# A change to a kernel

A Trainium2 kernel in raw Bass. Each change is traced through the code before it is run; then its result is given, and at the end why.

## The inputs

From the reference program:

~~~python
D_MODEL = 1024
BATCH = 1
SEQ = 256
DEPTH = 2
MLA_HEADS = 8
MLA_Q_LORA = 512
MLA_KV_LORA = 256
MLA_NOPE = 128
MLA_ROPE = 64
MLA_V = 128
ROPE_THETA = 10000.0
DIFF_HEADS = 8
DIFF_HEAD_DIM = 64
D_FF_DENSE = 2816
N_EXPERTS = 8
TOP_K = 2
D_FF_EXPERT = 3584
Q_BLOCK = 128
EPS = 1e-6
N_DENSE = (DEPTH + 1) // 2
N_MOE = DEPTH // 2
W_CQ = MLA_Q_LORA
W_CKV = MLA_KV_LORA
W_KR = MLA_ROPE
W_DQ = DIFF_HEADS * 2 * DIFF_HEAD_DIM
W_DK = DIFF_HEADS * 2 * DIFF_HEAD_DIM
W_DV = DIFF_HEADS * 2 * DIFF_HEAD_DIM
D_IN = W_CQ + W_CKV + W_KR + W_DQ + W_DK + W_DV
MLA_OUT = MLA_HEADS * MLA_V
DIFF_OUT = DIFF_HEADS * 2 * DIFF_HEAD_DIM
kernel_name = "hybrid_mla_diffattn_gated_moe_encoder"
~~~

The reference program's inputs, by name, type and shape:

~~~text
x: float32 [1, 256, 1024]
positions: int32 [1, 256]
attn_norm_g: float32 [2, 1024]
w_in: float32 [2, 1024, 3904]
w_gate: float32 [2, 1024, 2048]
mla_q_norm_g: float32 [2, 512]
mla_kv_norm_g: float32 [2, 256]
mla_w_uq: float32 [2, 512, 1536]
mla_w_ukv: float32 [2, 256, 2048]
mla_qn_nope_g: float32 [2, 128]
mla_qn_rope_g: float32 [2, 64]
mla_kn_nope_g: float32 [2, 128]
mla_kn_rope_g: float32 [2, 64]
diff_qn_g: float32 [2, 64]
diff_kn_g: float32 [2, 64]
diff_lam_q1: float32 [2, 64]
diff_lam_k1: float32 [2, 64]
diff_lam_q2: float32 [2, 64]
diff_lam_k2: float32 [2, 64]
diff_subln_g: float32 [2, 128]
w_branch_a: float32 [2, 1024, 1024]
w_branch_b: float32 [2, 1024, 1024]
w_out: float32 [2, 1024, 1024]
ffn_norm_g: float32 [2, 1024]
dense_w_gate: float32 [1, 1024, 2816]
dense_w_up: float32 [1, 1024, 2816]
dense_w_down: float32 [1, 2816, 1024]
moe_w_router: float32 [1, 1024, 8]
moe_w_gate: float32 [1, 8, 1024, 3584]
moe_w_up: float32 [1, 8, 1024, 3584]
moe_w_down: float32 [1, 8, 3584, 1024]
~~~

## The kernel

This version passes the check below. Parts that the changes do not touch are left out, as marked.

~~~python
from contextlib import ExitStack
import numpy as np
import concourse.bass as bass
from concourse import mybir
F32 = mybir.dt.float32
F32R = mybir.dt.float32r
BF16 = mybir.dt.bfloat16
U32 = mybir.dt.uint32
I32 = mybir.dt.int32
ALU = mybir.AluOpType
ACT = mybir.ActivationFunctionType
AX = mybir.AxisListType
P = 128
T = 256
TT = T // P
# ... lines 16 to 19 left out
QLB, KLB = 4, 2
ROPE = 64
# ... lines 22 to 35 left out
    at, n = {}, 0
    for name, width in parts:
        at[name] = (n, n + width)
# ... lines 39 to 58 left out
PRE = 2 * ATT_PIECES + len(DENSE)
PIECE = 2048
KV_WIDTH = KLB * P + ROPE
RAW, HIGH = 6, 4
def width(g):
    for l in range(DEPTH):
        if g - ATT_AT[l] in PIECES["kv"]:
            return 4 * KV_WIDTH
    return PIECE
# ... lines 68 to 167 left out
def bank_use(bank, k, rnd, e=0):
# ... lines 169 to 171 left out
def build(nc, x_rows, pos_row, pos_col, const, lam_vecs, w_pre, ffn_row, w_router, w_exp, out, h_rows, y_rows):
    with ExitStack() as ctx:
        def sem(name):
            return ctx.enter_context(nc.semaphore(name))
        def place(name, shape, at, dt=F32):
# ... lines 177 to 208 left out
        raw_at = [top[0] + n * 4 * PIECE for n in range(RAW)]
        raw = [keep(f"raw{n}", [PIECE]) for n in range(RAW)]
        low = [place(f"raw{n}_r", [PIECE], raw_at[n], F32R) for n in range(RAW)]
        high = [keep(f"hi{n}", [PIECE], F32R) for n in range(HIGH)]
# ... lines 213 to 253 left out
        w_raw = [place(f"w_raw{n}", [GRAN], at)[:] for n, at in enumerate(w_at)]
        w_low = [place(f"w_raw{n}_r", [GRAN], at, F32R)[:] for n, at in enumerate(w_at)]
        w_hi = [high[(PRE + n) % HIGH] for n in range(HIGH)] + [place(f"hi{4 + n}", [GRAN], base + (68 + 8 * n) * K, F32R) for n in range(HS - HIGH)]
# ... lines 257 to 265 left out
        S = place("S", [T], base + 102 * K, F32R)
        htok = place("htok", [TT, D], base + 104 * K)
        ranks = place("ranks", [2, P], base + 76 * K, BF16)
        herow = place("herow", [D], base + 104 * K)
        y_lo = place("y_lo", [D], base + 108 * K, F32R)
        zeros = place("zeros", [D], base + 108 * K)
        junk_r = place("junk_r", [D], base + 84 * K, BF16)
        ps = {b: ctx.enter_context(nc.psum_tensor(f"ps_{b}", [P, 2 * T], F32)) for b in BANKS}
# ... lines 274 to 280 stand in the diff
        piece_lo = sem("piece_lo")
        hi_used = sem("hi_used")
        piece_used = sem("piece_used")
        ident_in = sem("ident_in")
        x_in = [sem(f"x_in{n}") for n in range(3)]
        const_in = sem("const_in")
        blank_set = sem("blank_set")
# ... lines 288 to 297 left out
        h_hi_ready = sem("h_hi_ready")
        h_ready = sem("h_ready")
# ... lines 300 to 376 left out
        def zbuf(l, name):
            return zb[:, (l * len(CHUNKS) + CHUNKS.index("kv" if name == "kr" else name)) % 2]
        def zbuf_before(l, name):
# ... lines 380 to 383 left out
            return JOBS[i // len(CHUNKS), "KR" if before == "kv" else before + "b"]
        def table(which, k, t, n, half=slice(0, ROPE)):
            ap = tabs[:, which, k, t, half]
# ... lines 387 to 389 left out
        def h_count(l, which, blocks):
            return (2 * l + which) * DB + blocks
        def x_count(l, which):
            return {(0, 0): 0, (0, 1): 4, (1, 0): 8, (1, 1): 12}[l, which]
        block = ctx.enter_context(nc.Block())
        @block.sync
        def _(sp):
            a, b = CONST["ident"][0], CONST["gains"][1]
            sp.dma_start(cst[:, a:b], const[:, a:b]).then_inc(ident_in, 16)
            rows = x_rows.rearrange("(t p) d -> p t d", p=P)
# ... lines 400 to 415 stand in the diff
            for dst, src in ((lamv[:], lam_vecs), (posr[:], pos_row), (posc[:], pos_col)):
                sp.dma_start(dst, src).then_inc(pos_in, 16)
            for g in range(4, PRE):
                load(g)
            at = ATT_AT[1]
            sp.wait_ge(piece_used, at + 32)
            sp.dma_start(grow[:], ffn_row).then_inc(row_in, 16)
            sp.dma_start(wr[:], w_router).then_inc(row_in, 16)
            def fill(n, src):
                sp.dma_start(w_raw[n], src).then_inc(gran_full[n], 16)
            freed = [at + 32] * 4 + [at + 36, at + 37, at + 38] + [at + 40] * 4 + [at + 39, at + 40, at + 41]
            for n in range(WS):
                sp.wait_ge(piece_used, freed[n])
                fill(n, w_exp[n])
            sp.wait_ge(htok_ready, TT)
            sp.dma_start(h_rows.rearrange("(t p) d -> p t d", p=P), htok[:]).then_inc(rows_stored, 16)
            def one(arr, i):
                return arr[bass.ds(i, 1)].rearrange("a p n -> p (a n)")
            def refill(i, rnd):
                for n in range(WS):
                    sp.wait_ge(gran_done, along(n + 1 - WS, rnd, GRANS, i, WS))
                    fill(n, one(w_exp, i * WS + n))
            with sp.Fori(1, GRANS // WS) as i:
                refill(i, 0)
            sp.wait_ge(rounds_ready, 1)
            n = sp.value_load(nrnd[0:1, 0:1], min_val=1, max_val=MAX_ROUNDS)
            with sp.If(n > 1):
                with sp.Fori(1, n) as rnd:
                    with sp.Fori(0, GRANS // WS) as i:
                        refill(i, rnd)
                for half in range(2):
                    for t in range(TT):
                        sp.wait_ge(rows_out[t][half], MAX_ROUNDS)
            for half in range(2):
                for t in range(TT):
                    cols = slice(half * 512, (half + 1) * 512)
                    sp.wait_ge(rows_out[t][half], 1)
                    sp.dma_start(out[t * P:(t + 1) * P, cols], x_tok[:, t, cols]).then_inc(out_sent, 16)
            sp.wait_ge(out_sent, TT * 2 * 16)
        @block.tensor
        def _(pe):
# ... lines 457 to 475 left out
            def three(o, x_h, x_l, w_h, w_l, first, last):
                m = nc.tensor.matmul(o, x_h, w_h, start=first, stop=False)
# ... lines 478 to 480 left out
            def product(l, job, g, t, x, k0, nk, w, c0=0, pitch=None, first=False, last=False, ends=False):
                bank, n = JOBS[l, job]
                o = take(bank, n) if first else ps[bank]
                x_h, x_l = x
                for j in range(nk):
                    c = j * (pitch or w) + c0
                    cols = slice(t * P, (t + 1) * P)
                    m2, m = three(o[:, 0:w], x_h[:, k0 + j, cols], x_l[:, k0 + j, cols], high[g % HIGH][:, c:c + w],
                                  low[g % RAW][:, c:c + w], first and j == 0, last and j == nk - 1)
                if ends:
                    m2.then_inc(hi_used, 1)
                if last:
                    m.then_inc(full[bank], 1)
                    if ends:
                        release(piece_used)
                elif ends:
                    m.then_inc(piece_used, 1)
            def piece(g):
                pe.wait_ge(piece_lo, g + 1)
            def turn(l, job, srcs):
                bank, n = JOBS[l, job]
                o = take(bank, n)
                for b, src in enumerate(srcs):
# ... lines 504 to 515 left out
            def multiply_blank(n, ends=False):
                bank, _ = JOBS[0, "blank"]
                for i in range(n):
                    m = nc.tensor.matmul(ps[bank][:, 0:P], blank[:], blank[:], start=True, stop=True)
                    if ends and i == n - 2:
                        m.then_inc(full[bank], 1)
                if ends:
                    m.then_inc(free[bank], 1)
            def blocks_of(rows, blocks):
                return [rows[:, t, k * P:(k + 1) * P] for k in blocks for t in range(TT)]
            def turn_x(l, name, j):
                if l == 0 and name == "x":
                    pe.wait_ge(x_in[min(j, 2)], 16)
                elif j < 2:
                    pe.wait_ge(x_ready, x_count(l, 0 if name == "x" else 1) - 2)
                else:
                    pe.wait_ge(x_ready, x_count(l, 0 if name == "x" else 1))
                turn(l, f"{name}{j}", blocks_of(x_tok, (2 * j, 2 * j + 1)))
# ... lines 534 to 542 left out
                                     (mgT_hi, mgT_lo))
            def attention(l):
                at = ATT_AT[l]
                def proj(name, part, t, x=h):
                    g = at + PIECES[name][part]
                    if t == 0:
                        piece(g)
# ... lines 550 to 564 stand in the diff
                        piece(g)
                    product(l, f"{name}.{t}", g, t, lat, KLB, QLB, 512, first=True, last=True, ends=t == TT - 1)
                def key_value(name, c, t):
                    g = at + PIECES[name][0]
                    if c == 0 and t == 0:
                        piece(g)
                    product(l, f"{name}{c}.{t}", g, t, lat, 0, KLB, 512, c * 512, 1024, True, True,
# ... lines 572 to 575 left out
                def pair_scores(u):
# ... lines 577 to 579 left out
                    pair = [(v, open_(l, f"S{v}"), slice(64 * (v % 2), 64 * (v % 2) + 64)) for v in (u, u + 1)]
# ... lines 581 to 588 left out
                def scores(u):
                    d = u - HEADS
                    pe.wait_ge(operand, nth(OPERANDS, l, f"dk{d // 4}b"))
                    for c in range(2):
                        bank, _ = JOBS[l, f"E{d}.{c}"]
                        o = open_(l, f"E{d}.{c}")
                        r = slice(64 * c, 64 * c + 64)
# ... lines 596 to 606 left out
                def weigh(u):
# ... lines 608 to 613 left out
                    else:
                        d = u - HEADS
                        pe.wait_ge(value, nth(VALUES, l, f"dv{d // 4}.1"))
                        for q in range(TT):
                            for k in range(TT):
                                m = mm(o[:, q * P:(q + 1) * P], probT[:, u % 2, k, q * P:(q + 1) * P],
                                       blk(v_diff[:, k], d), k, TT)
# ... lines 621 to 638 stand in the diff
                proj("cq", 1, 0)
                proj("cq", 1, 1)
                proj("dq0", 0, 0)
                turn_z(l, "kv", "KV", (0, 1))
                proj("dq0", 0, 1)
                proj("dq0", 1, 0)
                turn_z(l, "cq", "cqa", (0, 1))
                turn_z(l, "cq", "cqb", (2, 3))
                proj("dq0", 1, 1)
                proj("dk0", 0, 0)
                proj("dk0", 0, 1)
                turn_z(l, "kr", "KR", (2,))
                proj("dk0", 1, 0)
                turn_z(l, "dq0", "dq0a", (0, 1))
                turn_z(l, "dq0", "dq0b", (2, 3))
                proj("dk0", 1, 1)
# ... lines 655 to 667 left out
                proj("dv0", 0, 0)
                turn_both("qn0")
                proj("dv0", 1, 0)
                turn_both("qr")
                proj("dv0", 0, 1)
                turn_both("kn0")
                proj("dv0", 1, 1)
# ... lines 675 to 680 left out
                def half(u, part):
                    name, t = beside[u - 1]
                    proj(name, part, t, rows_of.get(name, h))
# ... lines 684 to 704 left out
                proj("a1", 0, 0, oaT)
                proj("a1", 1, 0, oaT)
                proj("a1", 0, 1, oaT)
# ... lines 708 to 710 left out
                proj("a1", 1, 1, oaT)
# ... lines 712 to 714 left out
                proj("b0", 0, 0, obT)
                proj("b0", 0, 1, obT)
                pe.wait_ge(ob_ready, l * DB + DB)
                proj("b0", 1, 0, obT)
                proj("b0", 1, 1, obT)
                proj("b1", 0, 0, obT)
                proj("b1", 1, 0, obT)
                proj("b1", 0, 1, obT)
# ... lines 723 to 725 left out
                proj("b1", 1, 1, obT)
                def out_(part, c, t):
                    g = at + PIECES["o"][2 * part + c]
                    if t == 0:
                        piece(g)
                    product(l, f"o{c}.{t}", g, t, mgT, 4 * part, 4, 512, first=part == 0, last=part == 1,
                            ends=t == TT - 1)
# ... lines 733 to 744 left out
                turn_x(l, "f", 0)
                turn_x(l, "f", 1)
                out_(1, 1, 1)
            def dense(l):
                def in_(m, c, part, t):
                    g = DENSE_AT + DENSE.index((m, c, part))
                    if t == 0:
                        piece(g)
                    if c < FF_CHUNKS - 1:
                        product(l, f"ff{m}{c}.{t}", g, t, h, 4 * part, 4, 512, first=part == 0, last=part == 1,
                                ends=t == TT - 1)
                    else:
                        product(l, f"ff{m}{c}.{t}", g, t, h, 0, DB, 256, first=True, last=True, ends=t == TT - 1)
# ... lines 758 to 760 left out
                def down(c, part, cols, tiles):
                    g = DENSE_AT + DENSE.index(("d", c, part))
# ... lines 763 to 765 left out
                    for j in cols:
                        for t in tiles:
                            product(l, f"acc{j}.{t}", g, t, hidT, 2 * part, 2, 512, j * 512, D, c == 0 and part == 0,
                                    c == FF_CHUNKS - 1, j == 1 and t == TT - 1)
                pe.wait_ge(h_ready, h_count(l, 1, 4))
                for c in range(FF_CHUNKS - 1):
# ... lines 772 to 776 left out
                    if c == 0:
                        pe.wait_ge(h_ready, h_count(l, 1, DB))
# ... lines 779 to 847 left out
            def slot_columns(ready, value):
                pe.wait_ge(weights_ready, ready)
# ... lines 850 to 867 left out
            def experts(rnd):
# ... lines 869 to 877 left out
                def project(m_, s, e):
# ... lines 879 to 889 left out
                    m.then_inc(full[f"proj{m_}"], 1)
# ... lines 891 to 901 left out
                def down(s, k0, e):
# ... lines 903 to 908 left out
                    if isinstance(e, int) and e and c == EXP_CHUNKS - 1:
                        parts = [granule(k0 + half, e) for half in range(2)]
                        for b in range(2):
                            for f in range(4):
                                h, lo_ = parts[f // 2]
                                at_ = slice(f % 2 * D + b * 512, f % 2 * D + (b + 1) * 512)
# ... lines 915 to 921 left out
                    for half in range(2):
# ... lines 923 to 928 left out
                        for k, b in order:
                            f = half * 2 + k
                            at_ = slice(k * D + b * 512, k * D + (b + 1) * 512)
# ... lines 932 to 971 left out
                for half in range(2):
# ... lines 973 to 976 left out
                    for t, (bank, k) in enumerate(COMBINED[half]):
# ... lines 978 to 980 left out
            multiply_blank(5)
# ... lines 982 to 996 left out
        def _(act):
# ... lines 998 to 1004 left out
            A = nc.scalar.activation
            exp_ln = "natural_log_exp_and_others"
            def hi(g):
                if g >= PRE:
                    return
                act.wait_ge(piece_full[g % RAW], 16 * (g // RAW + 1))
                if g >= HIGH:
# ... lines 1012 to 1021 stand in the diff
                    k = 2 * j + b
                    A(hT_hi[:, k], o[:, b * T:(b + 1) * T], ACT.Identity,
                      scale=g_(l, "attn" if name == "x" else "ffn", k)).then_inc(h_hi_ready, 1)
            def roots(y, parts):
                act.drain()
                for total, dst, n, eps_ in parts:
                    A(dst, total, ACT.Ln, bias=eps_, scale=1.0 / n)
                act.drain()
                return A(y, y, ACT.Exp, scale=-0.5)
            def row_squares(l, which):
                if (l, which) == (0, 0):
                    for part in range(3):
                        act.wait_ge(x_in[part], 16)
                    act.wait_ge(eps_set, 1)
                else:
                    act.wait_ge(x_ready, x_count(l, which))
                n = 2 * l + which
                spare = junk_r if n == 2 * DEPTH - 1 else junk
                for t in range(TT):
                    act.drain()
                    A(spare[:], x_tok[:, t], ACT.Square, accum_out=ssx[:, n, t:t + 1])
                roots(rsx[:, n], [(ssx[:, n], rsx[:, n], D, eps[:, 0:1])]).then_inc(xs_ready, 1)
            def sums_of(l, *names):
                parts = []
                for name in names:
                    n = GROUP[name]
                    a, b = STAT[name]
                    first, per = KLB * P if name == "kr" else 0, (b - a) // TT
                    for t in range(TT):
                        o = of(l, f"{'kv' if name == 'kr' else name}.{t}")
                        c = slice(a + t * per, a + (t + 1) * per)
                        for i in range(per):
                            at = slice(first + i * n, first + (i + 1) * n)
                            A(junk[:, t * 512 + at.start:t * 512 + at.stop], o[:, at], ACT.Square,
                              accum_out=ss[:, c.start + i:c.start + i + 1])
                        parts.append((ss[:, c], ry[:, c], n,
                                      eps[:, 0:1] if name in FROM_LATENTS else epsx[:, 2 * l, t:t + 1]))
                act.wait_ge(rsx_ready, 2 * l + 1)
                roots(ry[:, STAT[names[0]][0]:STAT[names[-1]][1]], parts).then_inc(squared, 1)
            def squares(l, name, tiles=range(TT)):
# ... lines 1062 to 1064 left out
                for t in tiles:
                    o = of(l, f"{name}.{t}")
                    A(sq[:, t], o[:], ACT.Square).then_inc(sq_ready, 1)
            def roots_of(l, name):
# ... lines 1069 to 1072 left out
                parts = []
                for t in range(TT):
                    c = slice(a + t * per, a + (t + 1) * per)
                    parts.append((ss[:, c], ry[:, c], GROUP[name],
                                  eps[:, 0:1] if name in FROM_LATENTS else epsx[:, 2 * l, t:t + 1]))
                roots(ry[:, a:b], parts).then_inc(squared, 1)
            def turned_lat(l, job, at, n):
                o = of(l, job)
                for b in range(n):
                    i = at + b
                    gain = g_(l, "kv_lat", i) if i < KLB else g_(l, "q_lat", i - KLB)
                    A(lat_hi[:, i], o[:, b * T:(b + 1) * T], ACT.Identity, scale=gain).then_inc(lat_hi_ready, 1)
            def turned_op(l, z, tensor, gain=None, first=0):
                for j, half in enumerate("ab"):
                    o = of(l, z + half)
                    dst = two(tensor, (first + 2 * j) // 2)
                    if gain:
                        m = A(dst, o[:], ACT.Identity, scale=g_(l, gain))
                    else:
                        m = A(dst, o[:], ACT.Copy)
                    m.then_inc(operand, 1)
                    gave(l, z + half)
            def values(l, job, dst, t):
                o = of(l, job)
                if job[0] == "v":
                    m = A(dst, o[:], ACT.Copy)
                else:
                    m = A(dst, o[:], ACT.Identity, scale=rsx[:, 2 * l, t:t + 1])
                m.then_inc(value, 1)
                gave(l, job)
            def attention(l):
                at = ATT_AT[l]
                def exps(u):
                    if u < HEADS:
                        act.wait_ge(mla_max, l * HEADS + u + 1)
                        o = of(l, f"S{u}")
                        for q in range(TT):
                            n = 2 * (u % 2) + q
                            m = A(prob[:, u % 2, q], o[:, q * T:(q + 1) * T], ACT.Exp, bias=nmx[:, n:n + 1],
# ... lines 1112 to 1117 left out
                    for c in range(2):
                        for q in range(TT):
                            n = 4 + 4 * (d % 2) + 2 * c + q
                            m = A(dprob[:, d % 2, c, q], dprob[:, d % 2, c, q], ACT.Exp, bias=nmx[:, n:n + 1],
                                  scale=DIFF_SCALE, accum_out=sums[:, n:n + 1])
                    m.then_inc(diff_exp, 1)
                def turned_prob(u):
                    o = of(l, f"W{u}")
                    A(probT[:, u % 2].rearrange("p a b -> p (a b)"), o[:], ACT.Copy).then_inc(probT_ready, 1)
                    gave(l, f"W{u}")
                def high_oa(h):
                    o = of(l, f"C{h}")
                    A(oaT_hi[:, h], o[:, 0:T], ACT.Copy).then_inc(oa_hi_ready, 1)
                def ob_sums(d):
                    act.wait_ge(ob_copied, l * HEADS + d + 1)
                    for t in range(TT):
                        n = STAT["ob"][0] + t * HEADS + d
                        A(blk(junk, 4 * t + d % 4), blk(ob[:, t], d), ACT.Square, accum_out=ss[:, n:n + 1])
                def gate_rows(n, t):
                    o = of(l, f"g{n}.{t}")
                    A(gates[:, t, n * 512:(n + 1) * 512], o[:], ACT.Identity, scale=rsx[:, 2 * l, t:t + 1])
                    gave(l, f"g{n}.{t}")
                def mla_values(c):
                    for t in range(TT):
                        values(l, f"v{c}.{t}", v_mla[:, t, c * 512:(c + 1) * 512], t)
                def diff_values(c, t):
# ... lines 1144 to 1154 stand in the diff
                        hi(g)
                if l:
                    hi(at + 2)
                    act.preload_act_table_set(exp_ln)
                hi(at + 3)
                if l:
# ... lines 1161 to 1163 left out
                hi(at + 4)
                hi(at + 5)
                sums_of(l, "kv", "kr")
                hi(at + 6)
                sums_of(l, "cq")
                if l == 0:
                    act.wait_ge(angle_ready, 1)
                    A(cs[:, 1], ang[:], ACT.Sin)
                    A(cs[:, 0], revs[:], ACT.Sin).then_inc(sin_ready, 1)
                    act.preload_act_table_set(exp_ln)
                turned_lat(l, "KV", 0, KLB)
                hi(at + 7)
                turned_lat(l, "cqa", KLB, 2)
                turned_lat(l, "cqb", KLB + 2, 2)
                hi(at + 8)
# ... lines 1179 to 1181 left out
                A(krT[:], o[:, 0:T], ACT.Copy).then_inc(operand, 1)
                gave(l, "KR")
                hi(at + 9)
                turned_op(l, "dq0", dqT, "dq")
                hi(at + 10)
                squares(l, "dk0")
                hi(at + 11)
                roots_of(l, "dk0")
                squares(l, "qr")
                hi(at + 12)
# ... lines 1192 to 1195 left out
                if l == 0:
                    act.wait_ge(lam_dot, 1)
                    for d in range(DEPTH):
                        m = A(lams[:, d, 2:4], lams[:, d, 0:2], ACT.Exp)
                    m.then_inc(lam_exp, 1)
                hi(at + 13)
                squares(l, "qn0")
                roots_of(l, "qn0")
                hi(at + 14)
                squares(l, "kn0")
                hi(at + 15)
# ... lines 1207 to 1213 left out
                hi(at + 16)
# ... lines 1215 to 1217 left out
                for u in range(1, 2 * HEADS):
# ... lines 1219 to 1232 left out
                    hi(at + 16 + u)
# ... lines 1234 to 1251 left out
                hi(at + 32)
                turned_prob(last)
                ob_sums(HEADS - 1)
                c = slice(*STAT["ob"])
                roots(ry[:, c], [(ss[:, c], ry[:, c], P, eps[:, 0:1])]).then_inc(ob_squared, 1)
                hi(at + 33)
                act.drain()
                A(gates[:].rearrange("p a b -> p (a b)"), gates[:].rearrange("p a b -> p (a b)"), ACT.Sigmoid)\
                    .then_inc(gate_ready, 1)
                def turned_ob(j):
                    o = of(l, f"ob{j}")
                    for b in range(2):
                        A(obT_hi[:, 2 * j + b], o[:, b * T:(b + 1) * T], ACT.Identity, scale=g_(l, "sub"))\
                            .then_inc(ob_hi_ready, 1)
                def turned_merged(j):
                    o = of(l, f"m{j}")
                    A(two(mgT_hi, j), o[:], ACT.Copy).then_inc(mg_hi_ready, 1)
                turned_ob(0)
                turned_ob(1)
                hi(at + 34)
                turned_ob(2)
                turned_ob(3)
                hi(at + 35)
                for n in range(36, 39):
                    hi(at + n)
                turned_merged(0)
                turned_merged(1)
                hi(at + 39)
                if l < DEPTH - 1:
                    hi(at + 40)
                turned_merged(2)
                turned_merged(3)
                if l == DEPTH - 1:
                    hi(at + 40)
                hi(at + 41)
                hi(at + 42)
                hi(at + 43)
                if l == DEPTH - 1:
                    for k in range(EARLY):
                        act.wait_ge(hi_used, PRE - HIGH + k + 1)
                        act.wait_ge(gran_full[k], 16)
                        A(w_hi[k][:], w_raw[k], ACT.Copy).then_inc(gran_hi, 1)
            def dense(l):
# ... lines 1295 to 1299 left out
                def gate_out(c):
                    w = 512 if c < FF_CHUNKS - 1 else 256
                    for t in range(TT):
# ... lines 1303 to 1305 left out
                        A(silu[:, t, 0:w], o[:, 0:w], ACT.Silu, scale=rsx[:, 2 * l + 1, t:t + 1]).then_inc(ff_silu, 1)
                        gave(l, f"ffg{c}.{t}")
                def turned_hid(c):
                    for j in range(2 if c < FF_CHUNKS - 1 else 1):
                        o = of(l, f"h{c}.{j}")
                        A(two(hidT[0], j), o[:], ACT.Copy).then_inc(ff_hi_ready, 1)
# ... lines 1312 to 1337 left out
            def route(l):
                for j in (0, 2):
                    o = of(l, f"f{j}")
                    for b in range(2):
                        k = 2 * j + b
                        m = A(hT32[:, k], o[:, b * T:(b + 1) * T], ACT.Identity, scale=g_(l, "ffn", k))
# ... lines 1344 to 1348 left out
                A(w_hi[EARLY][:], w_raw[EARLY], ACT.Copy).then_inc(gran_hi, 1)
                act.wait_ge(route_exp_in, 1)
                A(sc1[:, 4], sc1[:, 3], ACT.Exp).then_inc(route_exp_out, 1)
            def gathered(bank_value):
                for half, bank in enumerate(("ctx", "trans1")):
                    o = fresh(bank, bank_value(bank))
                    A(he_hi[:, half * 4:half * 4 + 4].rearrange("p a b -> p (a b)"), o[:], ACT.Copy)\
                        .then_inc(he_hi_ready, 1)
            def scatter_matrix(value):
                o = fresh("proj2", value)
                A(S[:], o[:, 0:T], ACT.Copy).then_inc(scatter_ready, 1)
                act.drain().then_inc(free["proj2"], 1)
            def experts(rnd):
                def high(k, e):
# ... lines 1363 to 1366 left out
                    A(w_hi[k % HS][:], w_raw[n], ACT.Copy).then_inc(gran_hi, 1)
                def silu_of_gate(s, e):
                    o = fresh("proj0", step_use("proj0", s, rnd, e))
                    act.wait_ge(hid_ready, step_use("hid", s, rnd, e))
                    A(silu_e[:], o[:], ACT.Silu).then_inc(silu_ready, 1)
                    act.drain().then_inc(free["proj0"], 1)
                def turned(s, e):
                    o = fresh("trans0", step_use("trans0", s, rnd, e))
                    x_h = hidT_end[0] if isinstance(e, int) and e and s == EXP_CHUNKS - 1 else hidT_hi
                    A(x_h[:].rearrange("p a b -> p (a b)"), o[:], ACT.Copy).then_inc(hidT_hi_ready, 1)
                def outputs(e):
                    act.wait_ge(y_stored, along(16, rnd, 16 * STORED, e, 16))
                    for b in range(2):
                        y = y_hi if isinstance(e, int) and b == 0 else y_sent
                        o = fresh(f"score{b}", bank_use(f"score{b}", 0, rnd, e))
                        A(y[:, b * 512:(b + 1) * 512], o[:], ACT.Identity, scale=w_now[:, 0:1]).then_inc(y_hi_ready, 1)
                        if not isinstance(e, int) or b:
                            act.drain().then_inc(free[f"score{b}"], 1)
                def step(s, e, more_steps=True):
                    down0, next0 = first_gran(s) + 4, first_gran(s + 1)
                    if s:
                        high(down0, e)
                    if s == EXP_CHUNKS + 1:
                        outputs(e)
                    if s:
                        high(down0 + 1, e)
                    if more_steps:
                        high(next0, e)
# ... lines 1395 to 1397 left out
                    high(next0 + 1, e) if more_steps else high(next0, e)
                    if not more_steps:
                        high(next0 + 1, e)
                        return
                    high(next0 + 2, e)
                    high(next0 + 3, e)
                    if s == EXP_CHUNKS - 1:
                        gathered(lambda bank: bank_use(bank, 1, rnd, e))
                if not first_round(rnd):
                    for k in range(EARLY):
                        high(k, 0)
                gathered(lambda bank: bank_use(bank, 0, rnd))
                if not first_round(rnd):
                    high(EARLY, 0)
                if first_round(rnd):
                    act.wait_ge(rsx_ready, 2 * DEPTH)
                    for t in range(TT):
                        A(htok[:, t], htok[:, t], ACT.Identity, scale=rsx[:, 2 * DEPTH - 1, t:t + 1])\
# ... lines 1416 to 1447 left out
        def _(dve):
# ... lines 1449 to 1458 left out
                    op()
                    dve.drain()
            def lo(g):
                if g >= PRE:
                    return
                dve.wait_ge(piece_hi, g + 1)
# ... lines 1465 to 1480 stand in the diff
                gave(l, f"{name}{j}")
            def refine(m, y, t, a, b):
                m, y, t = m[:, a:b], y[:, a:b], t[:, a:b]
                dve.drain()
                then(lambda: V.tensor_tensor(t, y, y, ALU.mult),
                     lambda: V.scalar_tensor_tensor(t, t, -0.5, m, ALU.mult, ALU.mult),
                     lambda: V.scalar_tensor_tensor(y, t, 1.5, y, ALU.add, ALU.mult))
            def row_factors(l, which):
                n = 2 * l + which
# ... lines 1490 to 1496 left out
            def factors(l, *names):
                dve.wait_ge(squared, nth(SQUARED, l, names[0]))
                for name in names:
                    a, b = STAT[name]
                    n = (b - a) // TT
                    for t in range(TT):
                        c = slice(a + t * n, a + (t + 1) * n)
# ... lines 1504 to 1532 left out
            def scale_kv(l):
                factors(l, "kv", "kr")
                emptied(l, "kv")
                z = zbuf(l, "kv")
                for t in range(TT):
                    o = of(l, f"kv.{t}")
                    a, b = STAT["kv"][0] + t, STAT["kr"][0] + t
# ... lines 1540 to 1542 left out
                    V.tensor_scalar(rop[:, 0, t * ROPE:(t + 1) * ROPE], o[:, KLB * P:KV_WIDTH], ry[:, b:b + 1], None,
                                    ALU.mult).then_inc(kr_in, 1)
                    gave(l, f"kv.{t}")
# ... lines 1546 to 1552 left out
            def turned_lat(l, job, at, n):
                o = of(l, job)
                dve.wait_ge(lat_hi_ready, l * (KLB + QLB) + at + n)
                for b in range(n):
                    i = at + b
                    gain = g_(l, "kv_lat", i) if i < KLB else g_(l, "q_lat", i - KLB)
                    V.scalar_tensor_tensor(lat_lo[:, i], o[:, b * T:(b + 1) * T], gain, lat_hi[:, i].bitcast(F32),
                                           ALU.mult, ALU.subtract).then_inc(lat_ready, 1)
# ... lines 1561 to 1590 left out
            def distances():
                for q in range(TT):
                    V.tensor_scalar(dist[:, q], prow[:], poscf[:, q:q + 1], None, ALU.subtract)
# ... lines 1594 to 1597 left out
            def lambda_factors():
                dve.wait_ge(lam_exp, 1)
                for l in range(DEPTH):
                    V.tensor_tensor(lams[:, l, 4:5], lams[:, l, 3:4], lams[:, l, 2:3], ALU.subtract)
# ... lines 1602 to 1605 left out
            def attention(l):
# ... lines 1607 to 1653 left out
                def low_oa(h):
                    o = of(l, f"C{h}")
                    dve.wait_ge(oa_hi_ready, l * HEADS + h + 1)
                    V.tensor_tensor(oaT_lo[:, h], o[:, 0:T], oaT_hi[:, h].bitcast(F32), ALU.subtract)\
                        .then_inc(oa_ready, 1)
                    gave(l, f"C{h}")
                def ob_copy(d):
                    o = of(l, f"C{HEADS + d}")
                    V.tensor_copy(ob[:, :, d * P:(d + 1) * P], groups(o[:, 0:T], P)).then_inc(ob_copied, 1)
# ... lines 1663 to 1672 stand in the diff
                if l == 0:
                    lo(at + 3)
                    angles()
                else:
                    turned_x(l, "x", 2)
                    turned_x(l, "x", 3)
                row_factors(l, 0)
                if l:
                    lo(at + 3)
                lo(at + 4)
                scale_kv(l)
                lo(at + 5)
                scale(l, "cq")
                turned_lat(l, "KV", 0, KLB)
                lo(at + 6)
                turned_lat(l, "cqa", KLB, 2)
                turned_lat(l, "cqb", KLB + 2, 2)
                lo(at + 7)
                group_sums(l, "dq0")
                scale(l, "dq0")
                lo(at + 8)
# ... lines 1694 to 1697 left out
                lo(at + 9)
                scale(l, "dk0")
                lo(at + 10)
                group_sums(l, "qr")
                lo(at + 11)
                scale_qr(l)
                lo(at + 12)
                group_sums(l, "qn0")
                scale(l, "qn0")
                lo(at + 13)
# ... lines 1708 to 1710 left out
                lo(at + 14)
                scale(l, "kn1")
                lo(at + 15)
                lo(at + 16)
# ... lines 1715 to 1718 left out
                for u in range(1, 2 * HEADS):
# ... lines 1720 to 1730 left out
                    lo(at + 16 + u)
# ... lines 1732 to 1736 left out
                lo(at + 32)
# ... lines 1738 to 1745 left out
                lo(at + 33)
                def low_ob(j):
                    o = of(l, f"ob{j}")
                    dve.wait_ge(ob_hi_ready, l * DB + 2 * j + 2)
                    for b in range(2):
                        k = 2 * j + b
                        V.scalar_tensor_tensor(obT_lo[:, k], o[:, b * T:(b + 1) * T], g_(l, "sub"),
                                               obT_hi[:, k].bitcast(F32), ALU.mult, ALU.subtract).then_inc(ob_ready, 1)
                    gave(l, f"ob{j}")
                def merge_a(c):
                    for t in range(TT):
                        o = of(l, f"a{c}.{t}")
                        cols = slice(c * 512, (c + 1) * 512)
                        V.tensor_tensor(merged[:, t, cols], o[:], gates[:, t, cols], ALU.mult)
                        gave(l, f"a{c}.{t}")
                def merge_b(c):
                    for t in range(TT):
                        o = of(l, f"b{c}.{t}")
                        cols = slice(c * 512, (c + 1) * 512)
# ... lines 1765 to 1769 left out
                def low_merged(j):
                    o = of(l, f"m{j}")
                    dve.wait_ge(mg_hi_ready, l * 4 + j + 1)
                    V.tensor_tensor(two(mgT_lo, j), o[:], two(mgT_hi, j).bitcast(F32), ALU.subtract)\
# ... lines 1774 to 1779 left out
                lo(at + 34)
                low_ob(2)
                low_ob(3)
                lo(at + 35)
                merge_a(1)
                lo(at + 36)
                merge_b(0)
                lo(at + 37)
                lo(at + 38)
# ... lines 1789 to 1791 left out
                lo(at + 39)
                if l < DEPTH - 1:
                    lo(at + 40)
                low_merged(2)
                low_merged(3)
                if l == DEPTH - 1:
                    lo(at + 40)
                lo(at + 41)
                if l < DEPTH - 1:
                    add_rows(l, "o", 0)
                    lo(at + 42)
# ... lines 1803 to 1808 left out
            def first_low(k):
                dve.wait_ge(gran_hi, k + 1)
                V.tensor_tensor(w_low[k], w_raw[k], w_hi[k][:].bitcast(F32), ALU.subtract).then_inc(gran_lo, 1)
# ... lines 1812 to 1979 left out
            def low_outputs(number):
                dve.wait_ge(y_hi_ready, number(1))
                half = slice(0, 512)
                V.scalar_tensor_tensor(y_lo[:, half], ps["score0"][:], w_now[:, 0:1], y_hi[:, half].bitcast(F32),
                                       ALU.mult, ALU.subtract).then_inc(y_ready, 1)
# ... lines 1985 to 2025 left out
            def experts(rnd):
                def low(k, e):
# ... lines 2028 to 2253 left out
def layout(a):
# ... lines 2255 to 2266 left out
    w_pre = np.zeros((PRE, P, PIECE), np.float32)
# ... lines 2268 to 2287 left out
        for part in range(2):
# ... lines 2289 to 2291 left out
    for i, (m, c, part) in enumerate(DENSE):
# ... lines 2293 to 2325 left out
~~~

## The check

Each version is built for the chip and then run in the instruction-level simulator with its race detector on. The run must end, and the outputs must be finite and agree with the reference within bounds. A version can fail by a data race, a semaphore race, a deadlock, NaN or inf, wrong values, a read of memory that it has not written, or a refusal by the build. The simulator fills memory that was never written with NaN and refuses most reads of bytes that still belong to an earlier tile. The race detector takes semaphore waits and drains, with what follows from them, as order. Queue order serves between TensorE's matmuls and transposes, except in the row-tile case below; on another engine it does not order a compute instruction's write after an earlier compute instruction's read, whatever the distance. It also counts as data races, when nothing orders them, two engines on one PSUM bank and 32-partition quadrant, reads included; two matmuls from different row tiles of one tiling mode into one bank and quadrant; and two Pool instructions in which different Q7 cores both read or both write the same 16 partitions, the cores being counted from each operand's start partition. A wait on an engine's compute instruction covers its earlier compute instructions. Most reads of SBUF or PSUM bytes last written under another tensor's name are refused, padding included.

## Change 1, to the kernel above

~~~diff
--- before.py
+++ after.py
@@ -274,7 +274,10 @@
         full = {b: sem(f"{b}_full") for b in BANKS}
         free = {b: sem(f"{b}_free") for b in BANKS}
         piece_full = [sem(f"piece_full{n}") for n in range(RAW)]
-        first_full = sem("first_full")
+        first_full = [sem(f"first_full{n}") for n in range(3)]
+        second_full = sem("second_full")
+        second_hi = sem("second_hi")
+        second_lo = sem("second_lo")
         first_hi = sem("first_hi")
         first_lo = sem("first_lo")
         piece_hi = sem("piece_hi")
@@ -400,16 +403,21 @@
             def first_rows(n, cols):
                 sp.dma_start(x_tok[:, :, cols], rows[:, :, cols]).then_inc(x_in[n], 16)
             first_rows(0, slice(0, 256))
-            sp.dma_start(raw[0][:, 0:PIECE // 2], w_pre[0, :, 0:PIECE // 2]).then_inc(first_full, 16)
+            quarter = [slice(n * PIECE // 4, (n + 1) * PIECE // 4) for n in range(4)]
+            for n in range(2):
+                sp.dma_start(raw[0][:, quarter[n]], w_pre[0, :, quarter[n]]).then_inc(first_full[n], 16)
             first_rows(1, slice(256, 512))
-            sp.dma_start(raw[0][:, PIECE // 2:], w_pre[0, :, PIECE // 2:]).then_inc(piece_full[0], 16)
+            sp.dma_start(raw[0][:, quarter[2]], w_pre[0, :, quarter[2]]).then_inc(first_full[2], 16)
+            sp.dma_start(raw[0][:, quarter[3]], w_pre[0, :, quarter[3]]).then_inc(piece_full[0], 16)
             def load(g):
                 if g >= RAW:
                     sp.wait_ge(piece_used, g - RAW + 1)
                 w = width(g)
                 sp.dma_start(raw[g % RAW][:, 0:w], w_pre[g, :, 0:w]).then_inc(piece_full[g % RAW], 16)
             first_rows(2, slice(512, D))
-            load(1)
+            w, half_w = width(1), width(1) // 2
+            sp.dma_start(raw[1][:, 0:half_w], w_pre[1, :, 0:half_w]).then_inc(second_full, 16)
+            sp.dma_start(raw[1][:, half_w:w], w_pre[1, :, half_w:w]).then_inc(piece_full[1], 16)
             load(2)
             load(3)
             sp.dma_start(cst[:, b:], const[:, b:]).then_inc(const_in, 16)
@@ -550,15 +558,27 @@
                     product(l, f"{name}.{t}", g, t, x, 4 * part, 4, KV_WIDTH if name == "kv" else 512,
                             first=part == 0, last=part == len(PIECES[name]) - 1, ends=t == TT - 1)
                 def first_piece():
-                    for part, ready in enumerate((first_lo, piece_lo)):
-                        pe.wait_ge(ready, 1)
-                        pe.wait_ge(h_ready, 2 * part + 2)
+                    for k in range(4):
+                        if k < 3:
+                            pe.wait_ge(first_lo, k + 1)
+                        else:
+                            pe.wait_ge(piece_lo, 1)
+                        pe.wait_ge(h_ready, k + 1)
                         for t in range(TT):
-                            product(l, f"cq.{t}", at, t, h, 2 * part, 2, 512, 2 * part * 512, first=part == 0,
-                                    ends=part == 1 and t == TT - 1)
-                        if part == 0:
+                            product(l, f"cq.{t}", at, t, h, k, 1, 512, k * 512, first=k == 0,
+                                    ends=k == 3 and t == TT - 1)
+                        if k == 0:
+                            turn_x(l, "x", 1)
+                        if k == 2:
                             turn_x(l, "x", 2)
                             turn_x(l, "x", 3)
+                def second_piece():
+                    w, g = KV_WIDTH, at + 1
+                    for part, (ready, n) in enumerate(((second_lo, 1), (piece_lo, 2))):
+                        pe.wait_ge(ready, n)
+                        for t in range(TT):
+                            product(l, f"kv.{t}", g, t, h, 2 * part, 2, w, 2 * part * w, first=part == 0,
+                                    ends=part == 1 and t == TT - 1)
                 def whole(name, t):
                     g = at + PIECES[name][0]
                     if t == 0:
@@ -621,18 +641,17 @@
                     m.then_inc(full["ctx"], 1)
                 if l == 0:
                     turn_x(l, "x", 0)
-                    multiply_blank(4)
-                    turn_x(l, "x", 1)
-                    multiply_blank(4, True)
+                    multiply_blank(9, True)
                     first_piece()
+                    second_piece()
                 else:
                     pe.wait_ge(h_ready, h_count(l, 0, 4))
                     proj("cq", 0, 0)
                     turn_x(l, "x", 2)
                     turn_x(l, "x", 3)
                     proj("cq", 0, 1)
-                proj("kv", 0, 0)
-                proj("kv", 0, 1)
+                    proj("kv", 0, 0)
+                    proj("kv", 0, 1)
                 pe.wait_ge(h_ready, h_count(l, 0, DB))
                 proj("kv", 1, 0)
                 proj("kv", 1, 1)
@@ -1012,10 +1031,10 @@
                     act.wait_ge(hi_used, g - HIGH + 1)
                 w = width(g)
                 A(high[g % HIGH][:, 0:w], raw[g % RAW][:, 0:w], ACT.Copy).then_inc(piece_hi, 1)
-            def first_hi_half(part, full_):
+            def hi_part(g, n, parts, full_):
                 act.wait_ge(full_, 16)
-                c = slice(part * PIECE // 2, (part + 1) * PIECE // 2)
-                return A(high[0][:, c], raw[0][:, c], ACT.Copy)
+                w = width(g) // parts
+                return A(high[g][:, n * w:(n + 1) * w], raw[g][:, n * w:(n + 1) * w], ACT.Copy)
             def turned_x(l, name, j):
                 o = of(l, f"{name}{j}")
                 for b in range(2):
@@ -1144,11 +1163,14 @@
                     values(l, f"dv{c}.{t}", v_diff[:, t, c * 512:(c + 1) * 512], t)
                 turned_x(l, "x", 0)
                 if l == 0:
-                    first_hi_half(0, first_full).then_inc(first_hi, 1)
+                    hi_part(0, 0, 4, first_full[0]).then_inc(first_hi, 1)
+                    hi_part(0, 1, 4, first_full[1]).then_inc(first_hi, 1)
                 turned_x(l, "x", 1)
                 if l == 0:
-                    first_hi_half(1, piece_full[0]).then_inc(piece_hi, 1)
-                    hi(1)
+                    hi_part(0, 2, 4, first_full[2]).then_inc(first_hi, 1)
+                    hi_part(0, 3, 4, piece_full[0]).then_inc(piece_hi, 1)
+                    hi_part(1, 0, 2, second_full).then_inc(second_hi, 1)
+                    hi_part(1, 1, 2, piece_full[1]).then_inc(piece_hi, 1)
                     turned_x(l, "x", 2)
                     turned_x(l, "x", 3)
                     for g in range(2, HIGH - 1):
@@ -1465,16 +1487,17 @@
                 w = width(g)
                 V.tensor_tensor(low[g % RAW][:, 0:w], raw[g % RAW][:, 0:w], high[g % HIGH][:, 0:w].bitcast(F32),
                                 ALU.subtract).then_inc(piece_lo, 1)
-            def first_lo_half(part, hi_):
-                dve.wait_ge(hi_, 1)
-                c = slice(part * PIECE // 2, (part + 1) * PIECE // 2)
-                return V.tensor_tensor(low[0][:, c], raw[0][:, c], high[0][:, c].bitcast(F32), ALU.subtract)
+            def lo_part(g, n, parts, hi_, count):
+                dve.wait_ge(hi_, count)
+                w = width(g) // parts
+                c = slice(n * w, (n + 1) * w)
+                return V.tensor_tensor(low[g][:, c], raw[g][:, c], high[g][:, c].bitcast(F32), ALU.subtract)
             def turned_x(l, name, j):
                 which = 0 if name == "x" else 1
                 o = of(l, f"{name}{j}")
-                dve.wait_ge(h_hi_ready, h_count(l, which, 2 * j + 2))
                 for b in range(2):
                     k = 2 * j + b
+                    dve.wait_ge(h_hi_ready, h_count(l, which, k + 1))
                     V.scalar_tensor_tensor(hT_lo[:, k], o[:, b * T:(b + 1) * T],
                                            g_(l, "ffn" if which else "attn", k), hT_hi[:, k].bitcast(F32),
                                            ALU.mult, ALU.subtract).then_inc(h_ready, 1)
@@ -1663,10 +1686,13 @@
                     gave(l, f"C{HEADS + d}")
                 if l == 0:
                     turned_x(l, "x", 0)
-                    first_lo_half(0, first_hi).then_inc(first_lo, 1)
+                    lo_part(0, 0, 4, first_hi, 1).then_inc(first_lo, 1)
+                    lo_part(0, 1, 4, first_hi, 2).then_inc(first_lo, 1)
                     turned_x(l, "x", 1)
-                    first_lo_half(1, piece_hi).then_inc(piece_lo, 1)
-                    lo(1)
+                    lo_part(0, 2, 4, first_hi, 3).then_inc(first_lo, 1)
+                    lo_part(0, 3, 4, piece_hi, 1).then_inc(piece_lo, 1)
+                    lo_part(1, 0, 2, second_hi, 1).then_inc(second_lo, 1)
+                    lo_part(1, 1, 2, piece_hi, 2).then_inc(piece_lo, 1)
                     turned_x(l, "x", 2)
                     turned_x(l, "x", 3)
                 lo(at + 2)
~~~

### Trace

1. The hunks, in order.
- Semaphores: `first_full` becomes a list of three; `second_full`, `second_hi`, `second_lo` are new.
- SP: piece 0 loads in four quarters of 512 columns, piece 1 in two halves.
- PE: `first_piece` runs four blocks with `nk` = 1, and `turn_x(l, "x", 1)` moves inside it; `second_piece` is new, for the jobs `kv.0` and `kv.1`.
- PE order: `multiply_blank(9, True)` replaces 4 + 4; `proj("kv", 0, t)` remains only for l > 0.
- ACT: `hi_part` replaces `first_hi_half`.
- ACT order: three `first_hi`, one `piece_hi`, one `second_hi`, one `piece_hi` increment.
- DVE: `lo_part`; in `turned_x` the wait on `h_hi_ready` moves into the `b` loop, with count `k + 1` in place of `2 * j + 2`.
- DVE order: the matching `lo_part` calls.

2. DMA semaphores. Each of `first_full[0..2]` and `second_full` gets one DMA of 16. `piece_full[0]` gets quarter 3 only and `piece_full[1]` the second half only, so each still stands at 16 after the first fill, and `16 * (g // RAW + 1)` in `hi` gives 32 for g = 6 and 7 as before. No semaphore has two DMAs in flight, since `load(6)` waits for `piece_used` ≥ 1 and `load(7)` for ≥ 2.

3. Widths. Piece 0 is cq part 0, width 2048, quarter 512, which matches `c0 = k * 512` with w = 512. `second_piece` treats piece 1 as kv part 0: `KV_WIDTH` = 2·128 + 64 = 320, width 1280, half 640. SP loads 0:640 and 640:1280; `hi_part(1, n, 2)` and `lo_part(1, n, 2)` use w = 640. In `product`, part 0 has c = 0 and 320 (columns 0:640, blocks 0 and 1), part 1 has c = 640 and 960 (columns 640:1280, blocks 2 and 3). The old `proj("kv", 0, t)` used blocks 0 to 3 at pitch 320, the same columns. `PIECES` is left out; the old `hi(1)` right after piece 0 and the old PE order agree with g = at + 1. Fp32 offsets in elements stay aligned.

4. Chain per part. Quarter n < 3: DMA, `act.wait_ge(first_full[n], 16)`, Copy into `high[0]`, `first_hi` = n + 1, `dve.wait_ge(first_hi, n + 1)`, subtract into `low[0]`, `first_lo` = n + 1, `pe.wait_ge(first_lo, k + 1)`. Quarter 3 goes by `piece_full[0]`, `piece_hi` = 1, `piece_lo` = 1. `low[0]` lies over `raw[0]`; does a DVE write destroy a column that ACT has yet to read? Each write covers only the quarter that its own wait shows to be copied, so later quarters keep their raw bytes under the name `raw0`. Piece 1: `second_full`, `second_hi` 1, `second_lo` 1; then `piece_full[1]`, `piece_hi` 2, `piece_lo` 2. The counters `piece_hi` and `piece_lo` are 2 after piece 1, and `lo(2)` waits for 3 as before.

5. Release counts. `ends` is true once for piece 0 (k = 3, t = 1) and once for piece 1 (part 1, t = 1). `hi_used` and `piece_used` each get one increment per piece, on the final matmuls of that piece, and matmuls complete in program order. `first` is true only at k = 0 and part 0, so each bank starts its accumulation once.

6. Blocks of hT for PE. `pe.wait_ge(h_ready, k + 1)` precedes block k. `h_ready` = k + 1 follows the DVE write of `hT_lo[:, k]`, which follows `h_hi_ready` ≥ k + 1, so `hT_hi[:, k]` is also written. `second_piece` reads blocks 0 to 3 after the wait `h_ready` ≥ 4 at k = 3. These reads are closed.

7. Cycle of waits. PE: x0, blanks, k0 (needs `first_lo` 1, `h_ready` 1), x1, k1, k2 (`first_lo` 3, `h_ready` 3), x2, x3, k3, second piece. ACT: x0, q0, q1, x1, q2, q3, both halves, x2, x3. DVE: the same order. ACT's x1 needs PE's x1, which follows k0, which needs only DVE's x0 and q0. PE's k2 needs DVE's x1 and q2, which need ACT's x1 and q2, all reachable. PE's x2 and x3 take banks freed by `gave` in DVE's x0 and x1, if they reuse them; these come before q3. The bank of the job `"blank"` is left out: its `full` and `free` increments now come before x1 rather than after it, and the effect on the counts of that bank cannot be read from the printed lines. The printed waits form no cycle.

8. The moved wait in DVE's `turned_x`. The source is `o = of(l, f"{name}{j}")`, one PSUM tensor of shape `[P, 2 * T]` fp32: 512 · 4 = 2048 bytes per partition, exactly one bank, across all 128 partitions. ACT reads it twice: `A(hT_hi[:, k], o[:, b * T:(b + 1) * T], ...).then_inc(h_hi_ready, 1)` for b = 0, then b = 1. DVE reads it twice in `scalar_tensor_tensor(hT_lo[:, k], o[:, b * T:(b + 1) * T], ...)`.

9. Run for l = 0, j = 0. ACT b = 0 reads columns 0:256 and raises `h_hi_ready` to 1. ACT b = 1 then reads columns 256:512 and raises it to 2. DVE b = 0 waits for `h_count(0, 0, 1)` = 1 and reads columns 0:256. Does anything order DVE b = 0 against ACT b = 1? The old wait was `h_count(l, which, 2 * j + 2)` = 2, which put both ACT reads before any DVE read. The new wait covers only ACT b = 0. ACT does not wait on `h_ready` between its two reads, since its loop has no wait at all. DVE has no earlier wait on a later ACT instruction, because `turned_x(l, "x", 0)` comes first in its layer-0 sequence, ahead of every `lo_part`. The `of` in DVE concerns the bank filled by PE; its body is left out, but it stands before the loop and the old code needed the separate wait. So two engines read one bank and quadrant with no order.

10. Do disjoint columns help? The Trainium skill, on the page PSUM — Partial Sum Buffer, states that a ScalarE read and a VectorE read of one bank and quadrant collide even at disjoint columns, and that guarding has to be by bank and quadrant rather than by address. The check counts this as a data race, reads included. The timing also favours overlap: DVE b = 0 becomes ready at the moment ACT b = 0 completes, and ACT b = 1 waits for nothing from DVE.

11. Other trips. j = 1: DVE b = 0 waits for 3, ACT b = 1 gives 4; the waits before it reach only `first_hi` 2, which ACT issues before its x1, so the same race stands. j = 2: waits for 5 against 6, also open. j = 3: 7 against 8. Layer 1 starts at `h_count(1, 0, 1)` = 2·DB + 1 and repeats the pattern.

12. Weighing. The split loads, widths, counters and PE order close in steps 2 to 7, with the blank bank unseen. The fault of steps 9 to 11 is a missing order that holds on every schedule and arises at the first transposed block x0, before the moved x1 or any split piece is consumed. The forecast is a data race on the PSUM bank of x0 between ACT's read of columns 256:512 and DVE's read of columns 0:256.

Verdict before the run: it fails with a data race (chance of passing: 4 in 100).

### Result

The version failed with a data race.

~~~text
PsumBankConflict: PSUM bank conflict (core 0): DVE READ(ps_trans0) and the earlier Activation READ(ps_trans0) both use PSUM bank 5, partitions 0-31, and nothing orders them: the earlier instruction is Activation instruction #2 and engine DVE is only synchronized with Activation instructions through #1.
Prior Instruction I-7960 : ACT Activation out=[dt.float32r@hT_hi_114_set+256:[[2048, 128], [1, 256]]] in=[dt.float32@ps_trans0_set+256:[[512, 128], [1, 256]], 0, dt.float32@cst_49_set+129:[[872, 128], [1, 1]], 0] func=ActivationFunctionType.Identity  update:S[h_hi_ready]++1
Current Instruction I-10430 : DVE TensorScalarPtr wait:S[h_hi_ready]>=1 out=[dt.float32r@hT_lo_115_set:[[2048, 128], [1, 256]]] in=[dt.float32@ps_trans0_set:[[512, 128], [1, 256]], dt.float32@cst_49_set+128:[[872, 128], [1, 1]], dt.float32@hT_hi_114_set:[[2048, 128], [1, 256]]] op0=AluOpType.mult reverse0=False op1=AluOpType.subtract reverse1=False apply_transpose=False is_tensor_scalar_addr=False is_scalar_tensor_tensor=True is_tensor_tensor_scan=False negate_second_output=False  update:S[h_ready]++1
~~~

## Trying a fix

Steps 8 to 10 found this fault. `ps_trans0` is x0's bank 5; Activation #2 is the b = 1 read (`in` at +256), and I-10430, DVE's b = 0 read, waits for `h_hi_ready` >= 1, covering only #1. A repair must put both ACT reads first, for every j.

~~~diff
--- before.py
+++ after.py
@@ -1496,7 +1496,7 @@
                 which = 0 if name == "x" else 1
                 o = of(l, f"{name}{j}")
+                dve.wait_ge(h_hi_ready, h_count(l, which, 2 * j + 2))
                 for b in range(2):
                     k = 2 * j + b
-                    dve.wait_ge(h_hi_ready, h_count(l, which, k + 1))
                     V.scalar_tensor_tensor(hT_lo[:, k], o[:, b * T:(b + 1) * T],
                                            g_(l, "ffn" if which else "attn", k), hT_hi[:, k].bitcast(F32),
~~~

With `2 * j + 2` awaited before the loop, both ACT reads of each transposed bank precede both DVE reads, in either layer. No cycle arises: ACT's two reads wait for nothing from DVE between them, and PE's k = 0 block still needs only x0 and quarter 0. The split loads and per-block `h_ready` waits stay. The remaining risk is a hidden fault in the blank bank's counts or in left-out lines; both appear unlikely. Chance of passing: 88 in 100.

The patched version passed the check.

The run confirms that the patched version passes the whole check; it was not run on a chip. The patch cures the fault: before DVE's first read of a transposed bank it orders both of ACT's reads. Given up is the earlier start of DVE's b = 0 block beside ACT's b = 1 read. It puts `turned_x` on DVE back to its lines before the change. The split loads, new counters and PE order remain, so the passing run tested those hunks without the moved wait. That a repair must put both ACT reads first is too strict: any order between ACT's b = 1 read and DVE's b = 0 read would end this conflict, and a separate bank for each block would too.

## Why change 1 failed

The rule that decides the case is on the page PSUM — Partial Sum Buffer of the Trainium skill, and the check applies the same one: two engines may not use one bank and quadrant at once, even when both read and their columns are disjoint.

Before the change these reads were protected by `dve.wait_ge(h_hi_ready, h_count(l, which, 2 * j + 2))` ahead of the loop.

A chip could be harmed too: by that page, reads that overlap in time raise `PSUM_COLLISION`, status 1004, and mostly return wrong data. This version on a chip: not run.

The trace in hindsight. The cause was the right one: step 9 decided it, and step 10 supplied the rule. Step 3 rested on the left-out `PIECES`, step 7 on the unseen bank of `"blank"`, step 9 on the left-out body of `of`. The failing run settles `of`: it brought no order with ACT's second read. The patched version keeps the split loads and `multiply_blank(9, True)`, which closes the doubts of steps 3 and 7 for the simulator. The repeats in step 11 were not shown by a run of their own, since the failing run stopped at the first pair; the patch covers them too. Step 2's sentence that no semaphore has two DMAs in flight is true of the piece and part semaphores, but not of all: SP issues three DMAs on `pos_in` with no wait between them. The verdict does not rest on it. No second fault showed.

To carry over. When a wait between two engines that both use one PSUM tile is refined from per tile to per column block, compute whether the blocks share a 2 KiB bank and a 32-partition quadrant. If they do, each access by one engine has to be ordered, either way round, with each access by the other. Here ACT does not wait between its two reads, so DVE's first read has to wait for ACT's last read of that bank.
